# A change to a kernel

A Trainium2 kernel in raw Bass. Each change is traced through the code before it is run; then its result is given, and at the end why.

## The inputs

From the reference program:

~~~python
D_MODEL = 2048
BATCH = 1
SEQ = 256
DEPTH = 1
CHUNK = 64
Q_BLOCK = 128
N_BRANCH = 3
D_RNN = D_MODEL // 2
N_RNN_BLOCKS = 8
RNN_BLOCK = D_RNN // N_RNN_BLOCKS
CONV_WIDTH = 4
LRU_C = 8.0
N_HEADS = 8
HEAD_DIM = 128
D_ATTN = N_HEADS * HEAD_DIM
D_POOL = D_MODEL // 2
POOL_WINDOWS = (2, 4, 8, 16)
N_POOL_GROUPS = 4
POOL_GROUP = D_POOL // N_POOL_GROUPS
D_FF = ((-(-8 * D_MODEL // 3) + 255) // 256) * 256
NORM_EPS = 1e-6
IN_SIZES = (D_RNN, D_RNN, D_ATTN, D_ATTN, D_ATTN, N_HEADS, D_POOL, N_BRANCH * D_MODEL)
D_IN = D_RNN * 2 + D_ATTN * 3 + N_HEADS + D_POOL + N_BRANCH * D_MODEL
MIX_DIM = D_MODEL
RWKV_HEAD = 64
RWKV_DIM = MIX_DIM // 2
RWKV_HEADS = RWKV_DIM // RWKV_HEAD
RWKV_DECAY_LORA = max(32, int(round(1.8 * RWKV_DIM ** 0.5 / 32)) * 32)
RWKV_AAA_LORA = max(32, int(round(1.8 * RWKV_DIM ** 0.5 / 32)) * 32)
RWKV_MV_LORA = max(32, int(round(0.6 * RWKV_DIM ** 0.5 / 32)) * 32)
RWKV_GN_EPS = RWKV_HEAD * 1e-5
RWKV_L2_EPS = 1e-12
GDN_HEAD = 128
def setup_inputs(seed=0):
    out = dict(first_inputs(seed))
    for name, value in second_inputs(seed + 1).items():
        if name != "x":
            out[name + "_2"] = value
    return out
def setup_inputs(seed=0):
    import zlib
    import numpy as np
    out = dict(_drawn_inputs(seed))
    spreads = {}
    factors = {'b_rg': 37.67,
     'b_ig': 23.467,
     'rwkv_w_up_2': 8.0,
     'rwkv_a0_2': 3.591,
     'rwkv_k_k_2': 11.164,
     'rwkv_k_a_2': 2.701,
     'rwkv_r_k_2': 3.451,
     'rwkv_ln_w_2': 2.86,
     'rwkv_ln_b_2': 8.0,
     'gdn_norm_w_2': 3.067}
    for name, (base, spread) in spreads.items():
        noise = np.random.default_rng([zlib.crc32(name.encode()), seed]).standard_normal(out[name].shape)
        drawn = base * np.exp(spread * noise) if base else spread * noise
        out[name] = __import__('jax').numpy.asarray(drawn.astype(out[name].dtype))
    for name, factor in factors.items():
        out[name] = (out[name] * factor).astype(out[name].dtype)
    return out
~~~

## The kernel

This version passes the check below. Parts that the changes do not touch are left out, as marked.

~~~python
from contextlib import ExitStack
import concourse.bass as bass
from concourse import mybir
F32 = mybir.dt.float32
F32R = mybir.dt.float32r
ALU = mybir.AluOpType
ACT = mybir.ActivationFunctionType
AX_X = mybir.AxisListType.X
P = 128
T = 256
D = 2048
KT = D // P
NT = 8
H = 8
FF = 5632
FT = FF // P
CK = 4
CN = 512
KB = 1024
INV_LEVELS = (5, 5, 6)
NEG = -1.0e30
EPS1, EPS2 = 1e-6, 1e-5
class Gemm:
    ring, hi = 4, 2
    def __init__(self, before, strips, bodies, sources):
        self.strips, self.bodies, self.sources = strips, bodies, sources
        ring, hi = self.ring, self.hi
        self.per = sum(n for n, _ in strips)
        self.base = before.base + before.per * before.bodies if before else 0
        self.sbase = before.sbase + before.ns * before.bodies if before else 0
# ... lines 31 to 34 left out
        at = 0
# ... lines 36 to 39 left out
    def chunk(self, i, j):
        return self.base + i * self.per + j
    def landed(self, i, j):
        return 16 * (self.landed0[j % self.ring] + 1 + j // self.ring) + i * (16 * (self.per // self.ring))
    def strip(self, i, s):
        return self.sbase + i * self.ns + s
    @property
    def end(self):
        return self.base + self.per * self.bodies
def build(nc, a, out):
    ctx = ExitStack()
    with ctx:
        base = -(-nc.sbuf_base // 64) * 64
        RING, XO, HHO, HLO, HO = base, base + 48 * KB, base + 64 * KB, base + 80 * KB, base + 96 * KB
        WO = base + 112 * KB
        CO = WO + 80 * KB
        used = {}
        def at(name, shape, off, dt=F32):
            return nc.alloc_sbuf_tensor_at(name, shape, dt, offset=off)
        const_at = [CO]
        def const(name, shape, dt=F32):
            n = 4
            for s in shape[1:]:
                n *= s
            t = at(name, shape, const_at[0], dt)
            const_at[0] += -(-n // 32) * 32
            assert const_at[0] <= nc.sbuf_usable_end, name
            return t
        psum = ctx.enter_context(nc.psum_tensor("psum", [P, 8, 512], F32))
        def pair(s):
            return psum[:, 2 * (s % 4):2 * (s % 4) + 2, :].rearrange("p b (t n) -> p (b t) n", t=2)
        def bank(b):
            return psum[:, b, :]
        def token_pair(s):
            return psum[:, 2 * (s % 4):2 * (s % 4) + 2, :]
        def sem(name):
            return ctx.enter_context(nc.semaphore(name))
        raw = [at(f"weight_raw{s}", [P, CK, CN], RING + 8 * KB * s) for s in range(4)]
        lo = [at(f"weight_lo{s}", [P, CK, CN], RING + 8 * KB * s, F32R) for s in range(4)]
        hi = [at(f"weight_hi{s}", [P, CK, CN], RING + 32 * KB + 8 * KB * s, F32R) for s in range(2)]
        X = at("residual", [P, 2, D], XO)
        Hh = at("h_hi", [P, KT, T], HHO, F32R)
        Hl = at("h_lo", [P, KT, T], HLO, F32R)
        U = {0: at("u_in", [P, KT, T], HO), 1: at("u_ffn", [P, KT, T], WO + 32 * KB)}
        squared = {0: at("squares_in", [P, 2, D], WO), 1: at("squares_ffn", [P, 2, D], WO + 16 * KB)}
        squared2 = at("squares_gained", [P, 2, D], WO + 48 * KB)
        XG = at("x_gained", [P, 2, D], WO + 32 * KB)
        gain_row = at("gain_row", [P, D], WO + 72 * KB)
        rstd_diag = at("rstd_diag", [P, 2, P], WO + 78 * KB)
        Mh = at("mixed_hi", [P, KT, T], HO, F32R)
        Ml = [at("merged_lo", [P, KT, T], WO + 48 * KB, F32R), at("y_lo2", [P, KT, T], WO, F32R)]
        proj = at("proj1", [P, 6 * NT, T], WO)
        TO = WO + 48 * KB
# ... lines 93 to 102 left out
        Fh = at("ffn_hi", [P, FT, T], HO, F32R)
        Fl = at("ffn_lo", [P, FT, T], HO + FT * KB, F32R)
        act_gate = at("ffn_act", [P, 4, T], HO + 2 * FT * KB)
        act_up = at("ffn_act_up", [P, 4, T], HO + 2 * FT * KB + 4 * KB)
# ... lines 107 to 110 left out
        rstd = const("rstd", [P, T])
# ... lines 112 to 140 left out
            spans.append((ncols, sum(k for _, k in g)))
            for n, k in g:
                col[n] = ncols
                ncols += k
        def pcol(name, k=0, rows=P):
            return par1[0:rows, col[name] + k:col[name] + k + 1]
        low = [const(f"low_mask{n}", [P, P]) for n in range(7)]
        low0_t = const("low_mask0_t", [P, P])
        upper_strict = const("upper_strict64", [P, P])
        upper_incl = const("upper_incl64", [P, P])
        head_ones = const("head_ones64", [P, P])
        chunk_decay = const("chunk_decay", [P, NT, 4])
        state = const("rwkv_state", [P, NT, 64])
# ... lines 154 to 156 left out
        CH = 64
# ... lines 158 to 161 left out
        def slot(name, off, shape=(NT, T)):
            return at(name, [P, *shape], off)
# ... lines 164 to 202 left out
        def hc(x):
            h = 2 * (x % 8) + x // 8
            return slice(64 * h, 64 * h + 64)
        def hr(x):
            return slice(64 * (x // 8), 64 * (x // 8) + 64)
        def bc(m, n):
            return m[:].unsqueeze(1).to_broadcast([P, n, P])
        STEPS = {
# ... lines 211 to 223 left out
        def step(name):
            e, k = step_of[name]
            made[e] += 1
            assert made[e] == k, name
            return step_sem[e]
        def at_step(name):
            e, k = step_of[name]
            return step_sem[e], k
        sems = {}
        def S(name):
            if name not in sems:
                sems[name] = sem(name)
            return sems[name]
        landed = [sem(f"chunk_landed{s}") for s in range(4)]
        hi_ready, lo_ready = sem("chunk_hi_ready"), sem("chunk_lo_ready")
        chunks_used, strips_out = sem("chunks_used"), sem("strips_evacuated")
        par_landed = sem("params_landed")
        consts = sem("constants_built")
        x_piece = [sem(f"x_landed{q}") for q in range(4)]
        par_turned, par_ready, x_ready = sem("params_transposed"), sem("params_ready"), sem("x_ready")
        n_turned, n_u, n_sq, n_hi, n_diag, n_sum, n_mean, n_root, h_ready = (
            sem(f"norm_{x}") for x in ("transposed", "gained", "squared", "hi", "rstd_diag", "rstd_rows", "mean", "root", "split"))
        gain_landed, xg_ready, final_scaled = sem("gain_row_landed"), sem("x_gained"), sem("final_scaled")
        ffn_silu, ffn_up = sem("ffn_silu"), sem("ffn_up")
        y2_parts, y2_hi, y2_made = sem("y2_split"), sem("y2_hi"), sem("y2_made")
        merged_hi, y_hi = sem("merged_hi"), sem("y_hi")
        mw_landed, mix_tables = sem("mixer_weights_landed"), sem("mixer_tables_built")
        f_logits = sem("f_logits_summed")
        sp_abs, sp_exp = sem("softplus_abs"), sem("softplus_exp")
        pool_in, pool_mm = sem("pooled_ready"), sem("pool_product")
# ... lines 254 to 261 left out
        merged_sum, gate_sig, ffn_hi = sem("merged_added"), sem("gate_sigmoid"), sem("ffn_hi")
        pool_out, lru_iu, lam_ready = sem("pool_out"), sem("lru_gated_input"), sem("lambda_ready")
        ffn_sig, ffn_split = sem("ffn_sigmoid"), sem("ffn_split")
# ... lines 265 to 267 left out
        def sl(w, k, c):
            return w[:, CK * k:CK * k + CK, bass.ds(c, CN)]
        def h_rhs(kt):
            return Hh[:, kt, :], Hl[:, kt, :]
        def mixed_rhs(n):
            return lambda kt: (Mh[:, kt, :], Ml[n][:, kt, :])
# ... lines 274 to 277 left out
        GATES = 5128 + 1024
        def y_rhs(b):
            return lambda kt: (yh[b][:, kt, :], yl[b][:, kt, :])
# ... lines 281 to 288 left out
        up1 = Gemm(wo1, [(4, h_rhs)] * 2, FF // CN,
                   lambda i: [sl(w_f1, k, i * CN + s * FF) for s in range(2) for k in range(4)])
# ... lines 291 to 294 left out
        N_RWKV = 3360
# ... lines 296 to 301 left out
        up2 = Gemm(wo2, [(4, h_rhs)] * 2, FF // CN,
                   lambda i: [sl(w_gu2[s], k, i * CN) for s in range(2) for k in range(4)])
# ... lines 304 to 306 left out
        def wait(e, s, v):
            if isinstance(v, int) and v <= 0:
                return
            e.wait_ge(s, v)
        def settler(e, name):
            n = [0]
            def settle(ins):
                n[0] += 1
                ins.then_inc(chain[name], 1)
                e.wait_ge(chain[name], n[0])
            return settle
        def loops(e, g, body, last=None):
            last = g.bodies if last is None else last
            body(0)
            if last == 2:
                body(1)
            else:
                with e.Fori(1, last) as i:
                    body(i)
# ... lines 326 to 355 left out
            def load(g, i, *more):
                for j, src in enumerate(g.sources(i, *more)):
                    wait(sp, chunks_used, g.chunk(i, j) - g.ring + 1)
                    sp.dma_start(raw[j % g.ring][:], src).then_inc(landed[j % g.ring], 16)
            def loads(g, last=None):
                loops(sp, g, lambda i: load(g, i), last)
# ... lines 362 to 407 left out
        def _(gp):
            settle = settler(gp, "gpsimd")
            gp.memset(rows[1][:], 0.0).then_inc(step("rows_cleared"), 1)
            gp.memset(ident[:], 0.0)
            gp.memset(causal[:], 0.0)
            settle(gp.memset(ones[:], 1.0))
            gp.affine_select(out=ident[:], in_=ident[:], compare_op=ALU.not_equal, fill=1.0, base=0,
                             pattern=[[-1, P]], channel_multiplier=1).then_inc(consts, 1)
            gp.affine_select(out=causal[:], in_=causal[:], compare_op=ALU.is_ge, fill=NEG, base=0,
                             pattern=[[-1, P]], channel_multiplier=1).then_inc(consts, 1)
            gp.wait_ge(chunks_used, in1.end)
            for g, w in enumerate((2, 4, 8, 16)):
                gp.memset(recip_cnt[:, g, :], 1.0 / w)
            settle(gp.memset(selrow[:], 0.0))
            for g, w in enumerate((2, 4, 8, 16)):
                for t in range(w - 1):
                    gp.memset(recip_cnt[:, g, t:t + 1], 1.0 / (t + 1))
            gp.affine_select(out=selrow[:], in_=selrow[:], compare_op=ALU.not_equal, fill=1.0, base=0,
                             pattern=[[-1, H], [0, P]], channel_multiplier=1).then_inc(mix_tables, 1)
            def keep(m, base, pattern, cm):
                settle(gp.affine_select(out=m[:], in_=m[:], compare_op=ALU.is_ge, fill=0.0, base=base,
                                        pattern=pattern, channel_multiplier=cm))
            for m in (*low, low0_t, upper_strict, upper_incl, head_ones):
                settle(gp.memset(m[:], 1.0))
            for n in range(7):
                s = 2 ** n
                keep(low[n], -s, [[-s, P // s], [0, s]], 1)
                keep(low[n], 2 * s - 1, [[2 * s, P // (2 * s)], [0, 2 * s]], -1)
            keep(low0_t, -1, [[1, P]], -1)
            keep(low0_t, 0, [[-2, P // 2], [0, 2]], 1)
            for m in (upper_strict, upper_incl, head_ones):
                keep(m, 0, [[-CH, P // CH], [0, CH]], 1)
            keep(upper_strict, -1, [[1, P]], -1)
            keep(upper_incl, 0, [[1, P]], -1)
            keep(head_ones, CH - 1, [[CH, P // CH], [0, CH]], -1)
            gp.memset(state[:], 0.0).then_inc(S("rw_state"), 1)
            gp.wait_ge(*at_step("lora_mm"))
            settle(gp.memset(reset[:], 1.0))
            gp.memset(reset[:].rearrange("p k (c t) -> p (k c) t", t=CH)[:, :, 0:1], 0.0).then_inc(step("reset_built"), 1)
            gp.wait_ge(*at_step("gn_out"))
            gp.memset(neg_ls[:], 0.0)
            gp.memset(neg_ui[:], 0.0)
            settle(gp.memset(selrow2[:], 0.0))
            gp.affine_select(out=neg_ls[:], in_=neg_ls[:], compare_op=ALU.is_ge, fill=NEG, base=-1,
                             pattern=[[-1, P]], channel_multiplier=1)
            gp.affine_select(out=neg_ui[:], in_=neg_ui[:], compare_op=ALU.is_ge, fill=NEG, base=0,
                             pattern=[[1, P]], channel_multiplier=-1)
            gp.affine_select(out=selrow2[:], in_=selrow2[:], compare_op=ALU.not_equal, fill=1.0, base=0,
                             pattern=[[-1, H], [0, P]], channel_multiplier=1).then_inc(step("selrow2_built"), 1)
        @block.tensor
        def _(pe):
            mm, tr = nc.tensor.matmul, nc.tensor.transpose
            def turn_x(q, s, x):
                for k in range(4):
                    for t in range(2):
                        last = tr(pair(s)[:, k, t * P:(t + 1) * P], x[:, t, (4 * q + k) * P:(4 * q + k + 1) * P], ident[:])
                last.then_inc(n_turned, 1)
# ... lines 465 to 475 left out
            def rstd_rows(n):
                pe.wait_ge(n_diag, n + 1)
                for t in range(2):
                    last = mm(bank(7)[:, t * P:(t + 1) * P], ones[:], rstd_diag[:, t, :], start=(t == 0), stop=True,
                              skip_group_check=True)
                last.then_inc(n_sum, 1)
# ... lines 482 to 494 left out
            def product_tokens(g, i, j, acc, lhs, start, stop):
                pe.wait_ge(lo_ready, g.chunk(i, j) + 1)
                wh, wl = hi[j % g.hi], lo[j % g.ring]
                for t in range(2):
                    for k in range(CK):
                        xh, xl = lhs(k)
                        c = slice(t * P, (t + 1) * P)
                        mm(acc[:, t, :], xh[:, c], wh[:, k, :], start=(start and k == 0), stop=False, skip_group_check=True)
                        mm(acc[:, t, :], xh[:, c], wl[:, k, :], start=False, stop=False, skip_group_check=True)
                        last = mm(acc[:, t, :], xl[:, c], wh[:, k, :], start=False, stop=(stop and k == CK - 1),
                                  skip_group_check=True)
                last.then_inc(chunks_used, 1)
            def body(g, i, parts=None, n_norm=0, last_turn=None):
                j = 0
                for s, (n, rhs) in enumerate(g.strips):
                    wait(pe, strips_out, g.strip(i, s) - 1)
                    if g is mer and s == 3:
                        pe.wait_ge(y_ready, 3)
                    for c in range(n):
                        if parts is not None and s == 0:
                            pe.wait_ge(parts, 4 * n_norm + c + 1)
                        product(g, i, j, pair(s % 2), lambda k: rhs(CK * c + k), c == 0, c == n - 1)
                        if parts is not None and s == 0 and c == 0 and last_turn:
                            last_turn()
                        if parts is not None and s == 0 and c == n - 1:
                            rstd_rows(n_norm)
                        j += 1
            def normed(g, n_norm, last_turn=None):
                body(g, 0, h_ready, n_norm, last_turn)
                with pe.Fori(1, g.bodies) as i:
                    body(g, i)
            def out_product(g, parts, n_parts, n_norm):
                def turned(q):
                    pe.wait_ge(strips_out, g.sbase + q + 1)
                    if q >= 2:
                        pe.wait_ge(n_u, 4 * n_norm + q - 1)
                    turn_x(q, 2 + q % 2, X)
                for q in range(4):
                    wait(pe, strips_out, g.sbase + q - 1)
                    rhs = g.strips[0][1]
                    for c in range(4):
                        if q == 0:
                            pe.wait_ge(parts, n_parts + c + 1)
                        product_tokens(g, q // 2, 4 * (q % 2) + c, token_pair(q % 2), lambda k: rhs(CK * c + k), c == 0, c == 3)
                        if q and c == 0:
                            turned(q - 1)
                return lambda: turned(3)
            def downs(g, n, n_norm):
                def lhs(i):
                    return lambda k: (Fh[:, CK * i + k, :], Fl[:, CK * i + k, :])
                pe.wait_ge(ffn_split, n * (FF // CN) - 1)
                for i in range(g.bodies):
                    if i == g.bodies - 1:
                        pe.wait_ge(ffn_split, n * (FF // CN))
                    for j in range(4):
                        if i == 0 and j < 2:
                            pe.wait_ge(strips_out, g.sbase - 1 + j)
                        product_tokens(g, i, j, token_pair(j), lhs(i), i == 0, i == g.bodies - 1)
                        if n_norm and i == g.bodies - 1 and j > 0:
                            pe.wait_ge(xg_ready, j)
                            turn_x(j - 1, j - 1, XG)
            def last_of_down():
                pe.wait_ge(xg_ready, 4)
                turn_x(3, 3, XG)
            pe.wait_ge(par_ready, 1)
            normed(in1, 0)
            pe.wait_ge(strips_out, in1.sbase + in1.ns * in1.bodies)
            for k in range(KT):
                last = mm(bank(7)[0:H, 0:T], wf[:, k, :], U[0][:, k, :], start=(k == 0), stop=(k == KT - 1))
# ... lines 564 to 607 left out
            def turn(h):
                pe.wait_ge(sc_p, h + 1)
                if h >= 2:
                    pe.wait_ge(sc_pt, h - 1)
                for b in range(3):
                    last = tr(bank(6 + h % 2)[:, b * P:(b + 1) * P], probs[:, h % 2, b * P:(b + 1) * P], ident[:])
                last.then_inc(sc_t, 1)
            def mix(h):
                if h == 0:
                    pe.wait_ge(r_sig, NT)
                pe.wait_ge(sc_pt, h + 1)
                if h >= 2:
                    pe.wait_ge(sc_y, h - 1)
                o, c = bank(2 + h % 2), slice(h * P, (h + 1) * P)
                mm(o[:, 0:P], vtok[:, 0, c], probsT[:, h % 2, 0:P], start=True, stop=True, skip_group_check=True)
                mm(o[:, P:T], vtok[:, 0, c], probsT[:, h % 2, P:2 * P], start=False, stop=False, skip_group_check=True)
                mm(o[:, P:T], vtok[:, 1, c], probsT[:, h % 2, 2 * P:3 * P], start=False, stop=True,
                   skip_group_check=True).then_inc(sc_o, 1)
# ... lines 626 to 630 left out
                if h >= 2:
                    mix(h - 2)
            pe.wait_ge(y_ready, 1)
            with pe.Fori(0, mer.bodies) as i:
                body(mer, i)
            last_turn = out_product(wo1, merged_ready, 0, 1)
            normed(up1, 1, last_turn)
            downs(dn1, 1, 2)
            normed(in2, 2, last_of_down)
            pe.wait_ge(strips_out, in2.sbase + in2.ns * in2.bodies)
            pe.wait_ge(S("lora_w_landed"), 32)
            for b, o, m, c in ((0, 0, P, 0), (0, T, P, P), (1, 0, 32, 2 * P)):
                for k in range(KT):
# ... lines 644 to 664 left out
            def head_sums(src, b0, m):
                for n in range(NT):
                    last = mm(bank(b0 + n // 2)[:, (n % 2) * T:(n % 2 + 1) * T], m[:], src[:, n, :], start=(n % 2 == 0),
                              stop=True, skip_group_check=True)
                return last
# ... lines 670 to 792 left out
            for o in range(2):
                for c in range(2):
                    tk = slice(c * P, (c + 1) * P)
                    for b in range(2):
                        B = 4 + 2 * c + b
# ... lines 798 to 855 left out
                last = mm(b[:, o + P:o + T], v_new[:, h, :], aqk[:, 8 + h, :], start=False, stop=True, skip_group_check=True)
            last.then_inc(step("gd_o"), 1)
            pe.wait_ge(*at_step("gd_o_sq"))
            head_sums(o_sq, 4, ones).then_inc(step("gd_o_sum"), 1)
            pe.wait_ge(*at_step("gd_o_out"))
            last_turn = out_product(wo2, y2_parts, 0, 3)
            normed(up2, 3, last_turn)
            downs(dn2, 2, 0)
        @block.scalar
        def _(act):
            settle = settler(act, "scalar")
            A = nc.scalar.activation
            def squares(q, tmp, s, ready, x=X, sums=ssq):
                act.wait_ge(s, ready)
                c = slice(q * CN, (q + 1) * CN)
                for t in range(2):
                    last = A(tmp[:, t, c], x[:, t, c], ACT.Square, accum_out=sums[:, t, q:q + 1])
                last.then_inc(n_sq, 1)
            def high(n, q, u):
                act.wait_ge(n_u, 4 * n + q + 1)
                k = slice(4 * q, 4 * q + 4)
                A(Hh[:, k, :], u[:, k, :], ACT.Copy).then_inc(n_hi, 1)
            def root(k, r=rcol):
                act.wait_ge(n_mean, k)
                A(r[:], r[:], ACT.Sqrt).then_inc(n_root, 1)
            def chunks(g, i, j0, j1):
                for j in range(j0, j1):
                    act.wait_ge(landed[j % g.ring], g.landed(i, j))
                    wait(act, chunks_used, g.chunk(i, j) - g.hi + 1)
                    A(hi[j % g.hi][:], raw[j % g.ring][:], ACT.Copy).then_inc(hi_ready, 1)
            def split(g, i, out_of, j0=0):
                for j in range(j0, g.per):
                    chunks(g, i, j, j + 1)
                    if j == 1 and not (isinstance(i, int) and i == 0):
                        out_of(i - 1, g.ns - 1)
                    elif j > 1 and j - 2 in g.ends:
                        out_of(i, g.ends[j - 2])
            def strip_done(e, g, i, s):
                end = [j for j in g.ends if g.ends[j] == s][0]
                e.wait_ge(chunks_used, g.chunk(i, end) + 1)
            def nothing(i, s):
                pass
            def rest(g, out_of):
                split(g, 0, out_of, 4)
                with act.Fori(1, g.bodies) as i:
                    split(g, i, out_of)
# ... lines 902 to 908 left out
            def sp_e(n, x):
                act.wait_ge(sp_abs, n + 1)
                A(x, x, ACT.Exp, scale=-1.0).then_inc(sp_exp, 1)
# ... lines 912 to 937 left out
            def soft(h):
                act.wait_ge(sc_max, h + 1)
                if h >= 2:
                    act.wait_ge(sc_t, h - 1)
                b = bank(4 + h % 2)
                z = 2 * (h % 2)
                A(probs[:, h % 2, 0:P], b[:, 0:P], ACT.Exp, bias=neg_max[:, z:z + 1], accum_out=rowsum[:, z:z + 1])
                A(probs[:, h % 2, P:3 * P], b[:, P:3 * P], ACT.Exp, bias=neg_max[:, z + 1:z + 2],
                  accum_out=rowsum[:, z + 1:z + 2]).then_inc(sc_exp, 1)
            def turned(h):
                act.wait_ge(sc_t, h + 1)
                if h >= 2:
                    act.wait_ge(sc_o, h - 1)
                A(probsT[:, h % 2, :], bank(6 + h % 2)[:, 0:3 * P], ACT.Copy).then_inc(sc_pt, 1)
# ... lines 952 to 956 left out
            def gate(i, s):
                if s % 2 == 0:
                    act.wait_ge(strips_out, mer.strip(i, s) + 1)
                    A(sg[:], sg[:], ACT.Sigmoid).then_inc(gate_sig, 1)
                elif s % 6 == 5:
                    c = s // 6
                    act.wait_ge(merged_sum, i * 4 + 2 * c + 3)
                    m = slice(4 * c, 4 * c + 4) if isinstance(i, int) else bass.ds(8 * i + 4 * c, 4)
                    if isinstance(i, int):
                        m = slice(8 * i + 4 * c, 8 * i + 4 * c + 4)
                    A(Mh[:, m, :], merged[:, m, :], ACT.Copy).then_inc(merged_hi, 1)
            act.wait_ge(sc_o, H)
            chunks(mer, 0, 0, 2)
            act.wait_ge(sc_y, H)
            A(yh[1][:], t2[:], ACT.Copy).then_inc(y_hi, 1)
            A(yh[2][:], t4[:], ACT.Copy).then_inc(y_hi, 1)
            split(mer, 0, gate, 2)
            split(mer, 1, gate)
            chunks(wo1, 0, 0, 2)
            gate(1, 11)
            def residual_high(g, n):
                def f(i, s):
                    squares(2 * i + s, squared[1], strips_out, g.strip(i, s) + 1)
                    high(n, 2 * i + s, U[1])
                return f
            def ffn_gate(g, n):
                def f(i, s):
                    k = n * g.bodies
                    if s == 0:
                        act.wait_ge(strips_out, g.strip(i, 0) + 1)
                        wait(act, ffn_split, k + i)
                        A(act_up[:], act_gate[:], ACT.Sigmoid).then_inc(ffn_sig, 1)
                    else:
                        act.wait_ge(ffn_up, k + i + 1)
                        A(Fh[:, bass.ds(4 * i, 4), :], act_up[:], ACT.Copy).then_inc(ffn_hi, 1)
                return f
            def out_ffn(wo, up, dn, n_norm, n, rhs):
                f = residual_high(wo, n_norm)
                split(wo, 0, f, rhs)
                split(wo, 1, f)
                chunks(up, 0, 0, 2)
                f(1, 1)
                chunks(up, 0, 2, 4)
                root(n_root_of[n_norm])
                f = ffn_gate(up, n)
                rest(up, f)
                chunks(dn, 0, 0, 2)
                f(up.bodies - 1, 1)
                chunks(dn, 0, 2, 4)
                with act.Fori(1, dn.bodies - 1) as i:
                    chunks(dn, i, 0, 4)
            n_root_of = {1: 2, 3: 5}
            out_ffn(wo1, up1, dn1, 1, 0, 2)
            chunks(dn1, dn1.bodies - 1, 0, 4)
            for q in range(4):
# ... lines 1012 to 1022 left out
            for i, h, part in ((4, 0, "qk"), (5, 1, "v")):
                chunks(in2, i, 0, 6)
                act.wait_ge(*at_step(f"gd_cv_{part}"))
                A(cv[:, 8 * h:8 * h + 8, :], spare, ACT.Sigmoid).then_inc(step(f"gd_sig_{part}"), 1)
                chunks(in2, i, 6, 8)
            act.wait_ge(*at_step("lora_mm"))
# ... lines 1029 to 1121 left out
        def _(dve):
            settle = settler(dve, "vector")
            V = nc.vector
# ... lines 1125 to 1127 left out
            def gained(n, q, s, u, gain):
                dve.wait_ge(n_turned, 4 * n + q + 1)
                for k in range(4):
                    last = V.tensor_scalar(u[:, 4 * q + k, :], pair(s)[:, k, :], pcol(gain, 4 * q + k), None, ALU.mult)
                last.then_inc(n_u, 1)
            def low_part(n, q, u):
                dve.wait_ge(n_hi, 4 * n + q + 1)
                k = slice(4 * q, 4 * q + 4)
                V.tensor_tensor(Hl[:, k, :], u[:, k, :], Hh[:, k, :].bitcast(F32), ALU.subtract).then_inc(h_ready, 1)
            def inverse_root(k, squared_parts, eps, r=rcol, sums=ssq, times=None):
                dve.wait_ge(n_sq, squared_parts)
                settle(V.reduce_sum(r[:], sums[:], AX_X))
                if times is not None:
                    settle(V.tensor_tensor(r[:], r[:], times[:], ALU.mult))
                    settle(V.tensor_tensor(r[:], r[:], times[:], ALU.mult))
                V.tensor_scalar(r[:], r[:], 1.0 / D, eps, ALU.mult, ALU.add).then_inc(n_mean, 1)
                dve.wait_ge(n_root, k)
                settle(V.reciprocal(r[:], r[:]))
            def root_rows(n):
                for t in range(2):
                    last = V.tensor_scalar(rstd_diag[:, t, :], ident[:], rcol[:, t:t + 1], None, ALU.mult)
                last.then_inc(n_diag, 1)
                dve.wait_ge(n_sum, n + 1)
                settle(V.tensor_copy(rstd[:], bank(7)[:, 0:T]))
            def chunks(g, i, j0, j1):
                for j in range(j0, j1):
                    dve.wait_ge(hi_ready, g.chunk(i, j) + 1)
                    r = j % g.ring
                    V.tensor_tensor(lo[r][:], raw[r][:], hi[j % g.hi][:].bitcast(F32), ALU.subtract).then_inc(lo_ready, 1)
            def rstds(rows=P, n=4):
                return rstd[0:rows, :].unsqueeze(1).to_broadcast([rows, n, T])
            def split(g, i, out_of, j0=0, later=None, last=None):
                for j in range(j0, g.per):
                    chunks(g, i, j, j + 1)
                    first = isinstance(i, int) and i == 0
                    for d, f in enumerate((out_of, later, last)):
                        if f is None:
                            continue
                        if j == d and not first:
                            f(i - 1, g.ns - 1)
                        elif j > d and j - 1 - d in g.ends:
                            f(i, g.ends[j - 1 - d])
            def strip_done(e, g, i, s):
                end = [j for j in g.ends if g.ends[j] == s][0]
                e.wait_ge(chunks_used, g.chunk(i, end) + 1)
            def nothing(i, s):
                pass
# ... lines 1175 to 1187 left out
            def to_proj(g, dst):
                def f(i, s):
                    strip_done(dve, g, i, s)
                    V.tensor_tensor(dst[:, bass.ds(i * 8 + s * 4, 4), :], pair(s % 2), rstds(), ALU.mult).then_inc(strips_out, 1)
                return f
            def rest(g, out_of):
                split(g, 0, out_of, 4)
                with dve.Fori(1, g.bodies) as i:
                    split(g, i, out_of)
# ... lines 1197 to 1273 left out
            def row_max(h):
                dve.wait_ge(sc_mm, h + 1)
                if h >= 2:
                    dve.wait_ge(sc_exp, h - 1)
                b, z = bank(4 + h % 2), 2 * (h % 2)
                V.reduce_max(neg_max[:, z:z + 1], b[:, 0:P], AX_X)
                settle(V.reduce_max(neg_max[:, z + 1:z + 2], b[:, P:3 * P], AX_X))
                V.tensor_scalar(neg_max[:, z:z + 2], neg_max[:, z:z + 2], -1.0, None, ALU.mult).then_inc(sc_max, 1)
            def normalise(h):
                z = 2 * (h % 2)
                dve.wait_ge(sc_exp, h + 1)
                settle(V.reciprocal(rowsum[:, z:z + 2], rowsum[:, z:z + 2]))
                V.tensor_scalar(probs[:, h % 2, 0:P], probs[:, h % 2, 0:P], rowsum[:, z:z + 1], None, ALU.mult)
                V.tensor_scalar(probs[:, h % 2, P:3 * P], probs[:, h % 2, P:3 * P], rowsum[:, z + 1:z + 2], None,
                                ALU.mult).then_inc(sc_p, 1)
            def take(h):
                dve.wait_ge(sc_o, h + 1)
                V.tensor_copy(t2[:, h, :], bank(2 + h % 2)[:, 0:T]).then_inc(sc_y, 1)
# ... lines 1292 to 1303 left out
            def merge(i, s):
# ... lines 1305 to 1313 left out
                if b:
                    dve.wait_ge(merged_sum, i * 4 + 2 * c + b)
                V.tensor_tensor(dst, sg[:], pair(1), ALU.mult).then_inc(strips_out, 1)
                if b:
                    dve.wait_ge(strips_out, mer.strip(i, s) + 1)
                    V.tensor_tensor(m, m, gated[:], ALU.add).then_inc(merged_sum, 1)
            def merge_low(i, s):
                if s % 6 == 5:
                    c = s // 6
                    dve.wait_ge(merged_hi, i * 2 + c + 1)
                    k = bass.ds(i * 8 + 4 * c, 4)
                    V.tensor_tensor(Ml[0][:, k, :], merged[:, k, :], Mh[:, k, :].bitcast(F32), ALU.subtract).then_inc(merged_ready, 1)
# ... lines 1326 to 1331 left out
            merge_low(1, 11)
            def residual(g, n, gain):
                def f(i, s):
                    strip_done(dve, g, i, s)
                    q = 2 * i + s
                    r = X[:, :, q * CN:(q + 1) * CN]
                    V.tensor_tensor(r, r, token_pair(s), ALU.add).then_inc(strips_out, 1)
                return f
            def ffn(g, n):
                def f(i, s):
                    strip_done(dve, g, i, s)
                    k = n * g.bodies
                    if s == 0:
                        wait(dve, ffn_up, k + i)
                        V.tensor_tensor(act_gate[:], pair(0), rstds(), ALU.mult).then_inc(strips_out, 1)
                        return
                    dve.wait_ge(ffn_silu, k + i + 1)
                    V.tensor_tensor(act_up[:], pair(1), rstds(), ALU.mult).then_inc(strips_out, 1)
                    dve.wait_ge(strips_out, g.strip(i, 1) + 1)
                    V.tensor_tensor(act_up[:], act_gate[:], act_up[:], ALU.mult).then_inc(ffn_up, 1)
                def silu(i, s):
                    if s == 0:
                        dve.wait_ge(ffn_sig, n * g.bodies + i + 1)
                        V.tensor_tensor(act_gate[:], act_gate[:], act_up[:], ALU.mult).then_inc(ffn_silu, 1)
                def low(i, s):
                    if s == 1:
                        k = n * g.bodies
                        dve.wait_ge(ffn_hi, k + i + 1)
                        fh, fl = Fh[:, bass.ds(4 * i, 4), :], Fl[:, bass.ds(4 * i, 4), :]
                        V.tensor_tensor(fl, act_up[:], fh.bitcast(F32), ALU.subtract).then_inc(ffn_split, 1)
                return f, silu, low
            def out_ffn(wo, up, dn, n_norm, gain, eps, n, j0):
                f = residual(wo, n_norm, gain)
                gains = lambda i, s: gained(n_norm, 2 * i + s, 2 + s, U[1], gain)
                low = lambda i, s: low_part(n_norm, 2 * i + s, U[1])
                split(wo, 0, f, j0, gains, low)
                split(wo, 1, f, 0, gains, low)
                chunks(up, 0, 0, 1)
                f(1, 1)
                chunks(up, 0, 1, 2)
                gains(1, 1)
                chunks(up, 0, 2, 3)
                low(1, 1)
                chunks(up, 0, 3, 4)
                inverse_root({1: 2, 3: 5}[n_norm], {1: 8, 3: 20}[n_norm], eps)
                root_rows(n_norm)
                f, silu, low = ffn(up, n)
                split(up, 0, f, 4, silu, low)
                with dve.Fori(1, up.bodies) as i:
                    split(up, i, f, 0, silu, low)
                chunks(dn, 0, 0, 1)
                f(up.bodies - 1, 1)
                chunks(dn, 0, 1, 3)
                low(up.bodies - 1, 1)
                chunks(dn, 0, 3, 4)
                with dve.Fori(1, dn.bodies - 1) as i:
                    chunks(dn, i, 0, 4)
            def down_out(g, q, count):
                dve.wait_ge(chunks_used, g.end - 3 + q)
                c = slice(q * CN, (q + 1) * CN)
                V.tensor_tensor(X[:, :, c], X[:, :, c], token_pair(q), ALU.add).then_inc(x_ready, 1)
                dve.wait_ge(x_ready, count)
                V.tensor_tensor(XG[:, :, c], X[:, :, c], gain_row[:, c].unsqueeze(1).to_broadcast([P, 2, CN]),
                                ALU.mult).then_inc(xg_ready, 1)
# ... lines 1396 to 1424 left out
            def after(i, j):
                chunks(in2, i, j, j + 1)
                if j == 0:
                    f(i - 1, 1)
                    dve.wait_ge(strips_out, in2.strip(i, 0))
                elif j == 4:
                    f(i, 0)
# ... lines 1432 to 1540 left out
                    def masked(dst, m):
                        dve.wait_ge(S("rw_gram"), 20 * cp + q + 1)
                        return V.tensor_tensor(dst[:, u, :], bank(q % 8).rearrange("p (u n) -> p u n", u=4), bc(m, 4),
                                               ALU.mult).then_inc(S("rw_gram_out"), 1)
# ... lines 1545 to 1670 left out
INPUTS = ["x", "g_mix", "w_in", "b_forget", "conv_w", "conv_b", "w_rg", "b_rg", "w_ig", "b_ig", "lru_lambda", "w_pool",
# ... lines 1672 to 1676 left out
def kernel(**inputs):
# ... lines 1678 to 1682 left out
    for name in INPUTS:
        arrays[f"in_{name}"] = np.ascontiguousarray(inputs[name])
        args[name] = nc.dram_tensor(f"in_{name}", arrays[f"in_{name}"].shape, F32, kind="ExternalInput").ap()
    out = nc.dram_tensor("out_dram", (1, T, D), F32, kind="ExternalOutput").ap()
# ... lines 1687 to 1690 left out
~~~

## The check

Each version is built for the chip and then run in the instruction-level simulator with its race detector on. The run must end, and the outputs must be finite and agree with the reference within bounds. A version can fail by a data race, a semaphore race, a deadlock, NaN or inf, wrong values, a read of memory that it has not written, or a refusal by the build. The simulator fills memory that was never written with NaN and refuses most reads of bytes that still belong to an earlier tile.

## Change 1, to the kernel above

~~~diff
--- before.py
+++ after.py
@@ -70,6 +70,8 @@
             return psum[:, 2 * (s % 4):2 * (s % 4) + 2, :].rearrange("p b (t n) -> p (b t) n", t=2)
         def bank(b):
             return psum[:, b, :]
+        def quad(s, half):
+            return psum[:, 4 * s:4 * s + 4, half * T:(half + 1) * T]
         def token_pair(s):
             return psum[:, 2 * (s % 4):2 * (s % 4) + 2, :]
         def sem(name):
@@ -80,6 +82,7 @@
         X = at("residual", [P, 2, D], XO)
         Hh = at("h_hi", [P, KT, T], HHO, F32R)
         Hl = at("h_lo", [P, KT, T], HLO, F32R)
+        H2 = at("h_both", [P, 2, KT, T], HHO, F32R)
         U = {0: at("u_in", [P, KT, T], HO), 1: at("u_ffn", [P, KT, T], WO + 32 * KB)}
         squared = {0: at("squares_in", [P, 2, D], WO), 1: at("squares_ffn", [P, 2, D], WO + 16 * KB)}
         squared2 = at("squares_gained", [P, 2, D], WO + 48 * KB)
@@ -144,6 +147,7 @@
                 ncols += k
         def pcol(name, k=0, rows=P):
             return par1[0:rows, col[name] + k:col[name] + k + 1]
+        cross = at("ffn_cross", [P, 4, T], const_at[0])
         low = [const(f"low_mask{n}", [P, P]) for n in range(7)]
         low0_t = const("low_mask0_t", [P, P])
         upper_strict = const("upper_strict64", [P, P])
@@ -244,7 +248,8 @@
         n_turned, n_u, n_sq, n_hi, n_diag, n_sum, n_mean, n_root, h_ready = (
             sem(f"norm_{x}") for x in ("transposed", "gained", "squared", "hi", "rstd_diag", "rstd_rows", "mean", "root", "split"))
         gain_landed, xg_ready, final_scaled = sem("gain_row_landed"), sem("x_gained"), sem("final_scaled")
-        ffn_silu, ffn_up = sem("ffn_silu"), sem("ffn_up")
+        ffn_silu, ffn_up, ffn_cross, ffn_scaled, rows_read = (
+            sem(x) for x in ("ffn_silu", "ffn_up", "ffn_cross_copied", "ffn_gate_scaled", "rstd_rows_read"))
         y2_parts, y2_hi, y2_made = sem("y2_split"), sem("y2_hi"), sem("y2_made")
         merged_hi, y_hi = sem("merged_hi"), sem("y_hi")
         mw_landed, mix_tables = sem("mixer_weights_landed"), sem("mixer_tables_built")
@@ -427,6 +432,7 @@
             def keep(m, base, pattern, cm):
                 settle(gp.affine_select(out=m[:], in_=m[:], compare_op=ALU.is_ge, fill=0.0, base=base,
                                         pattern=pattern, channel_multiplier=cm))
+            gp.wait_ge(ffn_split, FF // CN)
             for m in (*low, low0_t, upper_strict, upper_incl, head_ones):
                 settle(gp.memset(m[:], 1.0))
             for n in range(7):
@@ -519,6 +525,36 @@
                         if parts is not None and s == 0 and c == n - 1:
                             rstd_rows(n_norm)
                         j += 1
+            def up_body(g, i, n_norm=0, last_turn=None):
+                for s in range(2):
+                    wait(pe, strips_out, g.strip(i, s) - 1)
+                    first = isinstance(i, int) and i == 0
+                    if first and s == 1:
+                        pe.wait_ge(strips_out, g.sbase)
+                        pe.wait_ge(rows_read, n_norm + 1)
+                    for c in range(4):
+                        if first and s == 0:
+                            pe.wait_ge(h_ready, 4 * n_norm + c + 1)
+                        j = 4 * s + c
+                        pe.wait_ge(lo_ready, g.chunk(i, j) + 1)
+                        wh, wl = hi[j % g.hi], lo[j % g.ring]
+                        for f in range(4):
+                            o = bank(4 * s + f).rearrange("p (h n) -> p h n", h=2)
+                            for k in range(CK):
+                                both = H2[:, :, CK * c + k, :]
+                                w = slice(f * P, (f + 1) * P)
+                                mm(o, wh[:, k, w], both, start=(c == 0 and k == 0), stop=False, skip_group_check=True)
+                                last = mm(o[:, 0, :], wl[:, k, w], both[:, 0, :], start=False, stop=(c == 3 and k == CK - 1),
+                                          skip_group_check=True)
+                        last.then_inc(chunks_used, 1)
+                        if first and s == 0 and c == 0 and last_turn:
+                            last_turn()
+                        if first and s == 0 and c == 3:
+                            rstd_rows(n_norm)
+            def ups(g, n_norm, last_turn=None):
+                up_body(g, 0, n_norm, last_turn)
+                with pe.Fori(1, g.bodies) as i:
+                    up_body(g, i)
             def normed(g, n_norm, last_turn=None):
                 body(g, 0, h_ready, n_norm, last_turn)
                 with pe.Fori(1, g.bodies) as i:
@@ -526,16 +562,16 @@
             def out_product(g, parts, n_parts, n_norm):
                 def turned(q):
                     pe.wait_ge(strips_out, g.sbase + q + 1)
-                    if q >= 2:
-                        pe.wait_ge(n_u, 4 * n_norm + q - 1)
                     turn_x(q, 2 + q % 2, X)
                 for q in range(4):
                     wait(pe, strips_out, g.sbase + q - 1)
+                    if q >= 2:
+                        pe.wait_ge(n_u, 4 * n_norm + q - 1)
                     rhs = g.strips[0][1]
                     for c in range(4):
                         if q == 0:
                             pe.wait_ge(parts, n_parts + c + 1)
-                        product_tokens(g, q // 2, 4 * (q % 2) + c, token_pair(q % 2), lambda k: rhs(CK * c + k), c == 0, c == 3)
+                        product_tokens(g, q // 2, 4 * (q % 2) + c, token_pair(2 + q % 2), lambda k: rhs(CK * c + k), c == 0, c == 3)
                         if q and c == 0:
                             turned(q - 1)
                 return lambda: turned(3)
@@ -547,8 +583,8 @@
                     if i == g.bodies - 1:
                         pe.wait_ge(ffn_split, n * (FF // CN))
                     for j in range(4):
-                        if i == 0 and j < 2:
-                            pe.wait_ge(strips_out, g.sbase - 1 + j)
+                        if i == 0 and j in (0, 2):
+                            pe.wait_ge(strips_out, g.sbase - 1 + j // 2)
                         product_tokens(g, i, j, token_pair(j), lhs(i), i == 0, i == g.bodies - 1)
                         if n_norm and i == g.bodies - 1 and j > 0:
                             pe.wait_ge(xg_ready, j)
@@ -634,7 +670,7 @@
             with pe.Fori(0, mer.bodies) as i:
                 body(mer, i)
             last_turn = out_product(wo1, merged_ready, 0, 1)
-            normed(up1, 1, last_turn)
+            ups(up1, 1, last_turn)
             downs(dn1, 1, 2)
             normed(in2, 2, last_of_down)
             pe.wait_ge(strips_out, in2.sbase + in2.ns * in2.bodies)
@@ -859,7 +895,7 @@
             head_sums(o_sq, 4, ones).then_inc(step("gd_o_sum"), 1)
             pe.wait_ge(*at_step("gd_o_out"))
             last_turn = out_product(wo2, y2_parts, 0, 3)
-            normed(up2, 3, last_turn)
+            ups(up2, 3, last_turn)
             downs(dn2, 2, 0)
         @block.scalar
         def _(act):
@@ -979,17 +1015,29 @@
                     squares(2 * i + s, squared[1], strips_out, g.strip(i, s) + 1)
                     high(n, 2 * i + s, U[1])
                 return f
-            def ffn_gate(g, n):
-                def f(i, s):
-                    k = n * g.bodies
-                    if s == 0:
-                        act.wait_ge(strips_out, g.strip(i, 0) + 1)
-                        wait(act, ffn_split, k + i)
-                        A(act_up[:], act_gate[:], ACT.Sigmoid).then_inc(ffn_sig, 1)
-                    else:
-                        act.wait_ge(ffn_up, k + i + 1)
-                        A(Fh[:, bass.ds(4 * i, 4), :], act_up[:], ACT.Copy).then_inc(ffn_hi, 1)
-                return f
+            def ffn_cross_copy(g, i, s):
+                act.wait_ge(chunks_used, g.chunk(i, 4 * s + 3) + 1)
+                act.wait_ge(strips_out, g.strip(i, s))
+                A(cross[:], quad(s, 1), ACT.Copy).then_inc(ffn_cross, 1)
+            def ffn_sigmoid(g, n, i):
+                act.wait_ge(ffn_scaled, n * g.bodies + i + 1)
+                wait(act, ffn_split, n * g.bodies + i)
+                A(act_up[:], act_gate[:], ACT.Sigmoid).then_inc(ffn_sig, 1)
+            def ffn_high(g, n, i):
+                act.wait_ge(ffn_up, n * g.bodies + i + 1)
+                A(Fh[:, bass.ds(4 * i, 4), :], act_up[:], ACT.Copy).then_inc(ffn_hi, 1)
+            def up_split(g, n, i, j0=0):
+                for j in range(j0, g.per):
+                    first = isinstance(i, int) and i == 0
+                    if j == 1 and not first:
+                        ffn_cross_copy(g, i - 1, 1)
+                    if j == 5:
+                        ffn_cross_copy(g, i, 0)
+                    chunks(g, i, j, j + 1)
+                    if j == 2 and not first:
+                        ffn_high(g, n, i - 1)
+                    if j == 6:
+                        ffn_sigmoid(g, n, i)
             def out_ffn(wo, up, dn, n_norm, n, rhs):
                 f = residual_high(wo, n_norm)
                 split(wo, 0, f, rhs)
@@ -998,11 +1046,14 @@
                 f(1, 1)
                 chunks(up, 0, 2, 4)
                 root(n_root_of[n_norm])
-                f = ffn_gate(up, n)
-                rest(up, f)
-                chunks(dn, 0, 0, 2)
-                f(up.bodies - 1, 1)
-                chunks(dn, 0, 2, 4)
+                up_split(up, n, 0, 4)
+                with act.Fori(1, up.bodies) as i:
+                    up_split(up, n, i)
+                chunks(dn, 0, 0, 1)
+                ffn_cross_copy(up, up.bodies - 1, 1)
+                chunks(dn, 0, 1, 3)
+                ffn_high(up, n, up.bodies - 1)
+                chunks(dn, 0, 3, 4)
                 with act.Fori(1, dn.bodies - 1) as i:
                     chunks(dn, i, 0, 4)
             n_root_of = {1: 2, 3: 5}
@@ -1148,7 +1199,8 @@
                     last = V.tensor_scalar(rstd_diag[:, t, :], ident[:], rcol[:, t:t + 1], None, ALU.mult)
                 last.then_inc(n_diag, 1)
                 dve.wait_ge(n_sum, n + 1)
-                settle(V.tensor_copy(rstd[:], bank(7)[:, 0:T]))
+                V.tensor_copy(rstd[:], bank(7)[:, 0:T]).then_inc(rows_read, 1)
+                dve.wait_ge(rows_read, n + 1)
             def chunks(g, i, j0, j1):
                 for j in range(j0, j1):
                     dve.wait_ge(hi_ready, g.chunk(i, j) + 1)
@@ -1335,31 +1387,33 @@
                     strip_done(dve, g, i, s)
                     q = 2 * i + s
                     r = X[:, :, q * CN:(q + 1) * CN]
-                    V.tensor_tensor(r, r, token_pair(s), ALU.add).then_inc(strips_out, 1)
+                    V.tensor_tensor(r, r, token_pair(2 + s), ALU.add).then_inc(strips_out, 1)
                 return f
             def ffn(g, n):
-                def f(i, s):
-                    strip_done(dve, g, i, s)
-                    k = n * g.bodies
+                def added(i, s):
+                    dve.wait_ge(ffn_cross, 2 * n * g.bodies + 2 * i + s + 1)
+                    dst = act_up if s else act_gate
                     if s == 0:
-                        wait(dve, ffn_up, k + i)
-                        V.tensor_tensor(act_gate[:], pair(0), rstds(), ALU.mult).then_inc(strips_out, 1)
-                        return
-                    dve.wait_ge(ffn_silu, k + i + 1)
-                    V.tensor_tensor(act_up[:], pair(1), rstds(), ALU.mult).then_inc(strips_out, 1)
-                    dve.wait_ge(strips_out, g.strip(i, 1) + 1)
-                    V.tensor_tensor(act_up[:], act_gate[:], act_up[:], ALU.mult).then_inc(ffn_up, 1)
-                def silu(i, s):
+                        wait(dve, ffn_up, n * g.bodies + i)
+                    else:
+                        dve.wait_ge(ffn_silu, n * g.bodies + i + 1)
+                    V.tensor_tensor(dst[:], quad(s, 0), cross[:], ALU.add).then_inc(strips_out, 1)
+                def scaled(i, s):
+                    dve.wait_ge(strips_out, g.strip(i, s) + 1)
+                    if s == 0:
+                        V.tensor_tensor(act_gate[:], act_gate[:], rstds(), ALU.mult).then_inc(ffn_scaled, 1)
+                    else:
+                        settle(V.tensor_tensor(act_up[:], act_up[:], rstds(), ALU.mult))
+                        V.tensor_tensor(act_up[:], act_gate[:], act_up[:], ALU.mult).then_inc(ffn_up, 1)
+                def finished(i, s):
                     if s == 0:
                         dve.wait_ge(ffn_sig, n * g.bodies + i + 1)
                         V.tensor_tensor(act_gate[:], act_gate[:], act_up[:], ALU.mult).then_inc(ffn_silu, 1)
-                def low(i, s):
-                    if s == 1:
-                        k = n * g.bodies
-                        dve.wait_ge(ffn_hi, k + i + 1)
+                    else:
+                        dve.wait_ge(ffn_hi, n * g.bodies + i + 1)
                         fh, fl = Fh[:, bass.ds(4 * i, 4), :], Fl[:, bass.ds(4 * i, 4), :]
                         V.tensor_tensor(fl, act_up[:], fh.bitcast(F32), ALU.subtract).then_inc(ffn_split, 1)
-                return f, silu, low
+                return added, scaled, finished
             def out_ffn(wo, up, dn, n_norm, gain, eps, n, j0):
                 f = residual(wo, n_norm, gain)
                 gains = lambda i, s: gained(n_norm, 2 * i + s, 2 + s, U[1], gain)
@@ -1375,14 +1429,17 @@
                 chunks(up, 0, 3, 4)
                 inverse_root({1: 2, 3: 5}[n_norm], {1: 8, 3: 20}[n_norm], eps)
                 root_rows(n_norm)
-                f, silu, low = ffn(up, n)
-                split(up, 0, f, 4, silu, low)
+                added, scaled, finished = ffn(up, n)
+                split(up, 0, added, 4, scaled, finished)
                 with dve.Fori(1, up.bodies) as i:
-                    split(up, i, f, 0, silu, low)
+                    split(up, i, added, 0, scaled, finished)
+                last = up.bodies - 1
                 chunks(dn, 0, 0, 1)
-                f(up.bodies - 1, 1)
-                chunks(dn, 0, 1, 3)
-                low(up.bodies - 1, 1)
+                added(last, 1)
+                chunks(dn, 0, 1, 2)
+                scaled(last, 1)
+                chunks(dn, 0, 2, 3)
+                finished(last, 1)
                 chunks(dn, 0, 3, 4)
                 with dve.Fori(1, dn.bodies - 1) as i:
                     chunks(dn, i, 0, 4)
~~~

### Trace

1. Hunks in order.
 - `quad(s, half)`: a view of PSUM banks 4s..4s+3, one 256-column half.
 - `H2`: an alias at `HHO`, shape [P, 2, KT, T].
 - `cross`: [P, 4, T] at `const_at[0]`, without advancing it.
 - Semaphores `ffn_cross`, `ffn_scaled`, `rows_read`.
 - GpSimd waits `ffn_split` >= 11 before the masks.
 - `up_body` and `ups`: strip s into banks 4s..4s+3, N = 512 moving.
 - `out_product`: output moves to `token_pair(2 + q % 2)`, and the `n_u` wait moves ahead of the product.
 - `downs`: waits at j = 0 and 2. Calls to `normed` become `ups`.
 - ScalarE: `ffn_cross_copy`, `ffn_sigmoid`, `ffn_high`, `up_split`, and the tail.
 - VectorE: `root_rows` signals `rows_read`, `residual` reads the new banks, `ffn` becomes `added`, `scaled`, `finished`, and the tail follows.

2. Does `H2` match its parts? `Hh` is 16 × 256 × 4 = 16 KB at `base + 64 KB`, and `Hl` starts at `base + 80 KB`, so index 1 of `H2` is `Hl`. The moving operand is [P, 2, 256] = 512 columns, and the output is one bank. TensorE reading SBUF and writing PSUM is legal. The writers are `high` and `low_part`, and `h_ready` is awaited at c + 1 for each c.

3. Accumulation: at c = 0, k = 0 the `wh` matmul has `start`, which clears the bank's bits and overwrites both halves. The `wl` matmul then adds to half 0. Each bank has one such start per strip. Page "PSUM — Partial Sum Buffer" of the Trainium skill says `last_mm` has no observable effect, so half 1 never receiving `stop` does not alter its sums. Half 0 holds wh·Hh + wl·Hh and half 1 holds wh·Hl, which are the three former terms.

4. Does `cross` destroy masks? It covers 4 × 256 × 4 = 4096 bytes, and `low` (7 × 512) plus `low0_t` (512) fill exactly those. In the first feed-forward, GpSimd holds the masks until `gp.wait_ge(ffn_split, FF // CN)`, 11, which follows the last `added`. In the second, `cross` is overwritten only after `wo2`, behind `gd_o_out`. The mask readers are partly left out (inverse); the printed order places them before that point.

5. `out_product` banks: q = 0 uses 4,5 and q = 1 uses 6,7; turn 0 goes to 4,5 after `strips_out >= sbase + 1`. Product q = 2 waits `n_u >= 4n + 1`, so turn 0 has been read. Could that hang? VectorE runs `gains` for q = 0 after chunk 5, and PE issues turn 0 after chunk 4 and then uses chunks 5 to 7 before waiting. No cycle arises. Product q = 3 waits `4n + 2`, which VectorE gives after chunk 9, while PE has turn 1 out after chunk 8. Turn 3 is issued after the first up chunk and uses banks 6,7 while up strip 0 uses 0 to 3. For `wo2`, banks 4 to 7 last held `head_sums(o_sq, 4, ones)`; the lines reading them are left out.

6. Bank 7 in body 0: `rstd_rows` writes it after c = 3, and strip 1 then waits `strips_out >= sbase` and `rows_read >= n_norm + 1`. `root_rows` needs `n_sum` and ScalarE's `root`, which follows up chunks 2 and 3, needing only chunks 0 and 1 used. This is closed. Its `rows_read` wait also settles the `rstd` write for VectorE.

7. Strip reuse: PE waits `strips_out >= strip(i,s) - 1`, meaning strip (i-1, s) has been evacuated. For i = 5, s = 1 that is sbase + 10, the count after strip (4,1). The increment is from `added`, which waited on `ffn_cross`, so both readers of the four banks are finished. ScalarE and VectorE never read one bank together, since `added` follows the copy's increment. VectorE has only one PSUM input there.

8. `ffn_cross` in feed-forward n has value 22n + 2i + s + 1 after copy (i, s); the wait matches. Copy (i, s) waits `strips_out >= strip(i, s)`, so the preceding reader of `cross` is done. Middle trip i = 5: ScalarE converts chunk 4, copies strip 0, converts chunks 5 and 6, then runs the sigmoid. VectorE runs chunk 4, `added(5,0)`, chunk 5, `scaled(5,0)`, chunk 6, `finished(5,0)`. `ffn_scaled` is made before VectorE needs chunk 6, and `hi_ready` for chunk 6 precedes the sigmoid. No cycle appears.

9. Now `scaled` at s = 1:
`settle(V.tensor_tensor(act_up[:], act_up[:], rstds(), ALU.mult))`
`V.tensor_tensor(act_up[:], act_gate[:], act_up[:], ALU.mult).then_inc(ffn_up, 1)`.
The second reads what the first writes. Does `settle` order them? It does `n[0] += 1`, `ins.then_inc(chain[name], 1)` and `e.wait_ge(chain[name], n[0])`. `n[0]` is a Python number fixed when the code is emitted.

10. Where is it emitted? `split(up, i, added, 0, scaled, finished)` stands under `with dve.Fori(1, up.bodies) as i:`; at j = 1 it calls `scaled(i - 1, 1)`. The call is emitted once and runs for i = 1..10. Let the chain hold m - 1 on entry, so the wait is for m.
 - i = 1: the multiply raises the chain to m, and the wait is real.
 - i = 2: the chain is already m, so `wait_ge(chain, m)` passes before that trip's multiply raises it to m + 1.
 - i = 10: the chain is at least m + 8 before the multiply, and the wait passes at once.

11. Does anything else separate the two? No instruction lies between them, and the `strips_out` wait precedes both. Page "VectorE: DVE Perf Modes" of the Trainium skill says the DRAIN does not make a same-engine read after write safe and asks for a semaphore. The replaced code used `dve.wait_ge(strips_out, g.strip(i, 1) + 1)`, whose value grew with i. From i = 2 the read of `act_up` is therefore unordered with its write.

12. The damage also spreads: after the loop the chain is 9 ahead of `n[0]`, so the tail's `scaled(last, 1)` and later VectorE settles wait on values already met.

13. `downs`: j = 0 waits sbase - 1 (banks 0 to 3 free) and j = 2 waits sbase (banks 4 to 7 free). Sound.

14. Weighing: bank moves, aliases and cross-engine counts close on printed waits. The `settle` under `Fori` does not, and it holds on every schedule from the loop's second trip in the first feed-forward. The stale wait resembles a semaphore fault, but what is left unordered is a write and read of `act_up`. The forecast is a data race reported there.

Verdict before the run: it fails with a data race (chance of passing: 4 in 100).

### Result

The version read memory that it had not written, or went out of bounds.

~~~text
RuntimeError: Attempt to read data for sbuf tensor h_both_62 (id: 19) accessed memory that's potentially conflicting with
  - h_hi_60 (line 58, 
~~~

## Trying a fix

The message, cut after `h_hi_60 (line 58, `, refuses a read through `h_both_62` (id 19). `H2` is its own allocation over `Hh` and `Hl`, but `high` and `low_part` write under those two names, so `up_body` reads bytes that still belong to other tensors. The added `H2 = at("h_both", ...)` sets this off; step 2 checked only addresses. Writers and readers need one allocation. Slicing `Hh` and `Hl` from `H2` supplies it everywhere and keeps the 512-column matmul.

The run stopped before the separate slip of steps 9 to 12 could count: `settle` inside `Fori` waits for a fixed number. It needs a count that grows with `i`. `ffn_scaled` can give it by counting both strips, with ScalarE's wait renumbered. `cross` and the masks are each written and read under their own names.

~~~diff
--- before.py
+++ after.py
@@ -81,7 +81,7 @@
         hi = [at(f"weight_hi{s}", [P, CK, CN], RING + 32 * KB + 8 * KB * s, F32R) for s in range(2)]
         X = at("residual", [P, 2, D], XO)
-        Hh = at("h_hi", [P, KT, T], HHO, F32R)
-        Hl = at("h_lo", [P, KT, T], HLO, F32R)
         H2 = at("h_both", [P, 2, KT, T], HHO, F32R)
+        Hh = H2[:, 0, :, :]
+        Hl = H2[:, 1, :, :]
         U = {0: at("u_in", [P, KT, T], HO), 1: at("u_ffn", [P, KT, T], WO + 32 * KB)}
         squared = {0: at("squares_in", [P, 2, D], WO), 1: at("squares_ffn", [P, 2, D], WO + 16 * KB)}
@@ -1021,5 +1021,5 @@
                 A(cross[:], quad(s, 1), ACT.Copy).then_inc(ffn_cross, 1)
             def ffn_sigmoid(g, n, i):
-                act.wait_ge(ffn_scaled, n * g.bodies + i + 1)
+                act.wait_ge(ffn_scaled, 2 * n * g.bodies + 2 * i + 1)
                 wait(act, ffn_split, n * g.bodies + i)
                 A(act_up[:], act_gate[:], ACT.Sigmoid).then_inc(ffn_sig, 1)
@@ -1404,5 +1404,6 @@
                         V.tensor_tensor(act_gate[:], act_gate[:], rstds(), ALU.mult).then_inc(ffn_scaled, 1)
                     else:
-                        settle(V.tensor_tensor(act_up[:], act_up[:], rstds(), ALU.mult))
+                        V.tensor_tensor(act_up[:], act_up[:], rstds(), ALU.mult).then_inc(ffn_scaled, 1)
+                        dve.wait_ge(ffn_scaled, 2 * n * g.bodies + 2 * i + 2)
                         V.tensor_tensor(act_up[:], act_gate[:], act_up[:], ALU.mult).then_inc(ffn_up, 1)
                 def finished(i, s):
~~~

All accesses to the normalised halves now carry one tensor's name, and the addresses do not move. `ffn_scaled` reaches 2(11n + i) + 1 after the gate and one more after the up multiply, so both waits follow the trip. Left-out uses of `Hh` or `Hl` may need a tensor rather than a view. The two-half read may be judged by its whole span against `high` writing later tiles, and a further hidden fault is possible. A pass is likelier than not. Chance of passing: 72 in 100.

The patched version passed the check.

The pass confirms that one allocation with two sliced views satisfies the checker, also for left-out uses of `Hh` and `Hl`; the patched version was not run on a chip. The first hunk moves no byte and only changes ownership. The growing `ffn_scaled` wait cures the `settle` fault in code, giving up no part of the change, but neither hunk was tested alone. "step 2 checked only addresses" is false: it also named the writers and `h_ready`.

## Why change 1 failed

The deciding rule is stated under "The check": the simulator "refuses most reads of bytes that still belong to an earlier tile". Before the change, `Hh` and `Hl` were each written and read under one name in the printed lines.

On a chip the reads through `H2` would return the intended values: the addresses coincide and `h_ready` orders the writes before them. This failure is the checker's objection only. The `settle` fault is separate: a wait inside `Fori` for an increment made on each trip, on a semaphore that is never lowered, needs a value that grows with the trip.

The trace in hindsight. Step 2 went wrong. It asked "Does `H2` match its parts?" and closed on offsets, writers and `h_ready`, assuming that a write under one allocation serves a read under another. The check's wording and the three separate `at(...)` lines showed otherwise. In the passing kernel the overlaps of `raw` with `lo` and of `U[1]` with `XG` have printed writes under each name before the reads under it; `H2` had none.

Step 14 also ranked wrongly: it counted the aliases as closed, and the first `H2` read comes in body 0, before the second trip of `Fori` that step 10 needs.

The second fault of steps 9 to 12 stands on the code, but no run reported it. The patched version does not have it: `dve.wait_ge(ffn_scaled, 2 * n * g.bodies + 2 * i + 2)` grows with `i`. ScalarE's wait for the odd count stays safe, because VectorE makes the next increment only after `ffn_silu`, which follows ScalarE's `ffn_sig`.

To carry over. When a change adds a second allocation over live bytes, check which name each write uses before the first read through the new name; matching offsets and ordered semaphores do not satisfy a checker that tracks ownership by tensor.
